# A change to a kernel

A Trainium2 kernel in Tile. Each change is traced through the code before it is run; then its result is given, and at the end why.

## The inputs

From the reference program:

~~~python
D_MODEL = 1024
BATCH = 1
SEQ = 256
DEPTH = 2
N_MEM = 256
EPS = 1e-6
NEG_INF = -1e30
Q_BLOCK = 128
DIFF_HEADS = 8
DIFF_QK_DIM = 64
DIFF_V_DIM = 2 * DIFF_QK_DIM
DIFF_QK_WIDTH = 2 * DIFF_HEADS * DIFF_QK_DIM
DIFF_WIDTH = DIFF_HEADS * DIFF_V_DIM
DIL_GROUPS = ((128, 1), (512, 4), (2048, 16))
N_DIL_GROUPS = len(DIL_GROUPS)
DIL_HEADS = 4
DIL_HEAD_DIM = 128
DIL_WIDTH = DIL_HEADS * DIL_HEAD_DIM
DIL_QKV_WIDTH = N_DIL_GROUPS * DIL_WIDTH
MEM_HEADS = 4
MEM_HEAD_DIM = 128
MEM_WIDTH = MEM_HEADS * MEM_HEAD_DIM
N_BRANCH = 3
REL_BUCKETS = 32
REL_MAX_DIST = 1024
N_BIAS_HEADS = DIFF_HEADS + N_DIL_GROUPS * DIL_HEADS
IN_SIZES = (DIFF_QK_WIDTH, DIFF_QK_WIDTH, DIFF_WIDTH, DIFF_WIDTH,
            DIL_QKV_WIDTH, DIL_QKV_WIDTH, DIL_QKV_WIDTH, DIL_WIDTH,
            MEM_WIDTH, MEM_WIDTH, N_BRANCH * D_MODEL)
N_IN = sum(IN_SIZES)
DEPTH_2 = 4
N_MIXERS = 3
HEAD_DIM = 64
RMS_EPS = 1e-6
SWA_Q_HEADS = D_MODEL // HEAD_DIM
SWA_KV_HEADS = SWA_Q_HEADS // 4
def setup_inputs(seed=0):
    out = dict(first_inputs(seed))
    for name, value in second_inputs(seed + 1).items():
        if name != "x":
            out[name + "_2"] = value
    return out
def setup_inputs(seed=0):
    import zlib
    import numpy as np
    out = dict(_drawn_inputs(seed))
    spreads = {}
    factors = {'g_norm': 3.313,
     'g_mem': 8.0,
     'swa_sinks_2': 8.0,
     'gla_b_gate_2': 5.036,
     'gla_head_norm_2': 5.271}
    for name, (base, spread) in spreads.items():
        noise = np.random.default_rng([zlib.crc32(name.encode()), seed]).standard_normal(out[name].shape)
        drawn = base * np.exp(spread * noise) if base else spread * noise
        out[name] = __import__('jax').numpy.asarray(drawn.astype(out[name].dtype))
    for name, factor in factors.items():
        out[name] = (out[name] * factor).astype(out[name].dtype)
    return out
~~~

## The kernel

This version passes the check below. Parts that the changes do not touch are left out, as marked.

~~~python
import math
from contextlib import ExitStack
import numpy as np
import concourse.bass as bass
import concourse.tile as tile
from concourse import mybir
from concourse._compat import with_exitstack
F32 = mybir.dt.float32
F32R = mybir.dt.float32r
U8 = mybir.dt.uint8
AF = mybir.ActivationFunctionType
ALU = mybir.AluOpType
AX = mybir.AxisListType
PSUM = bass.MemoryType.PSUM
D = 1024
T = 256
NKT = 8
DEPTH = 2
DEPTH_2 = 4
D_FF = 2816
NFF = D_FF // 128
EPS = 1e-6
NEG = -1e30
BIG = 3e38
DIL_SCALE = 128 ** -0.5
LAM_INIT = [0.8 - 0.6 * math.exp(-0.3 * l) for l in range(DEPTH)]
LEVELS = (32, 16, 8, 4, 2, 1)
HP = 400
SPLITS = 2
ADA_SPLITS = 4
ADA_SLABS = 225
PERM = np.concatenate([np.arange(0, T, 2), np.arange(1, T, 2)])
TE, TO = 256, 512
PV_GNORM, PV_GMEM, PV_GFIN = 0, 16, 32
PV_GAIN, PV_FIN2, PV_HN, PV_ADAB = 40, 104, 112, 114
PV_N = PV_ADAB + 4 * 48
def block1_columns():
    o = np.cumsum([0, 1024, 1024, 1024, 1024, 1536, 1536, 1536, 512, 512, 512, 3072])
    dq, dk, dv, dg, lq, lk, lv, lg, mq, mg, mgate = o[:11]
    units = []
    def r(a, n):
        return np.arange(a, a + n)
    for u in range(4):
        for base in (dq, dk):
            units.append(np.concatenate([r(base + m * 512 + u * 128, 128) for m in range(2)]))
        units.append(r(dv + u * 256, 256))
    for hp in range(2):
        for h in (2 * hp, 2 * hp + 1):
            t = [r(b + g * 512 + h * 128, 128) for b in (lq, lk) for g in range(3)]
            for i in range(0, 6, 2):
                units.append(np.concatenate(t[i:i + 2]))
# ... lines 52 to 58 left out
U_DIFF, U_DIL, U_MQ, U_DG, U_LG, U_MG, U_GATE = 0, 12, 30, 32, 36, 38, 40
SWA_ORDER = [8 * m + 4 * e + j for m in range(2) for j in range(4) for e in range(2)]
class Kern:
    def __init__(self, ctx, tc, a):
        self.ctx, self.tc, self.nc, self.a = ctx, tc, tc.nc, a
        nc = self.nc
        self.const = ctx.enter_context(tc.tile_pool(name="const", bufs=1))
        self.slab = ctx.enter_context(tc.tile_pool(name="slab", bufs=1))
        self.act = ctx.enter_context(tc.tile_pool(name="act", bufs=1))
        self.hp = ctx.enter_context(tc.tile_pool(name="hp", bufs=2))
        self.psms = ctx.enter_context(tc.tile_pool(name="psms", bufs=1, space=PSUM))
# ... lines 70 to 77 left out
    def uid(self, s):
        self.nuid += 1
        return f"{s}{self.nuid}"
    def ctile(self, shape, name, dt=F32):
        return self.const.tile(shape, dt, tag=name, name=name)
    def load_consts(self):
# ... lines 84 to 90 left out
        self.eps = self.ctile([128, 1], "eps")
        nc.gpsimd.memset(self.eps, EPS)
        self.ones = {}
        for n in (1024, 256, 128):
            t = self.ctile([128, 128], f"ones{n}")
            nc.gpsimd.memset(t, 1.0 / n)
            self.ones[n] = t
        craw = self.ctile([128, NKT], "craw")
# ... lines 99 to 101 left out
        self.onesr = self.ctile([128, 128], "onesr", F32R)
        nc.scalar.activation(self.onesr, self.ones[128], AF.Copy, scale=128.0)
        self.cact = self.ctile([128, NKT], "cact")
        nc.scalar.activation(self.cact, craw, AF.Exp, scale=-1.0)
        nc.vector.tensor_scalar(self.cact, self.cact, 1.0, None, ALU.add)
        nc.vector.reciprocal(self.cact, self.cact)
        nc.vector.tensor_mul(self.cact, self.cact, craw)
        self.sinks = self.ctile([128, 2 * 16], "sinks")
        nc.scalar.dma_start(self.sinks, bass.AP(a["sinks"].tensor, 0, [[0, 128], [1, 32]]))
        self.nsinks = self.ctile([128, 2 * 16], "nsinks")
        nc.vector.tensor_scalar(self.nsinks, self.sinks, -1.0, None, ALU.mult)
    def split(self, src, H, L):
        self.nc.scalar.copy(H, src)
        self.nc.vector.tensor_sub(L, src, H.bitcast(F32))
    def load_slab(self, dram):
        nc = self.nc
        raw = self.slab.tile([128, 2048], F32, tag="raw", name=self.uid("raw"), bufs=4)
        nc.sync.dma_start(raw, dram)
        parts = []
        for i in range(2):
            H = self.slab.tile([128, 1024], F32R, tag="wh", name=self.uid("wh"), bufs=4)
            L = self.slab.tile([128, 1024], F32R, tag="wl", name=self.uid("wl"), bufs=4)
            for q in range(SPLITS):
                n = 1024 // SPLITS
                c = slice(q * n, (q + 1) * n)
                self.split(raw[:, i * 1024 + q * n:i * 1024 + (q + 1) * n], H[:, c], L[:, c])
            parts.append((H, L))
        self.slab_count += 1
        while self.ada_steps < self.slab_count * 96 / ADA_SLABS:
            self.ada_steps += 1
            next(self.ada, None)
        return parts
    def ada_stream(self):
        nc, a = self.nc, self.a
        for i in range(DEPTH_2):
            m = self.ctile([128, 48], f"modc{i}")
            for g in range(3):
                acc = self.slab.tile([128, 2048], F32, tag="adaacc", name=self.uid("acc"), bufs=1)
                for kt in range(NKT):
                    raw = self.slab.tile([128, 2048], F32, tag="raw", name=self.uid("raw"), bufs=4)
                    nc.sync.dma_start(raw, a["ada"][i, g, kt])
                    for i2 in range(ADA_SPLITS):
                        n = 2048 // ADA_SPLITS
                        cs = slice(i2 * n, (i2 + 1) * n)
                        if kt == 0:
                            nc.vector.tensor_scalar(acc[:, cs], raw[:, cs], self.cact[:, 0:1], None,
                                                    ALU.mult)
                        else:
                            nc.vector.scalar_tensor_tensor(
                                acc[:, cs], raw[:, cs], self.cact[:, kt:kt + 1], acc[:, cs],
                                ALU.mult, ALU.add)
                    if kt < NKT - 1:
                        yield
                row = self.slab.tile([128, 512], F32, tag="adarow", name=self.uid("row"), bufs=1)
                for i2 in range(2):
                    H = self.slab.tile([128, 1024], F32R, tag="wh", name=self.uid("wh"), bufs=4)
                    L = self.slab.tile([128, 1024], F32R, tag="wl", name=self.uid("wl"), bufs=4)
                    self.split(acc[:, i2 * 1024:(i2 + 1) * 1024], H, L)
                    for n in range(2):
                        ps = self.psms.tile([128, 512], F32, tag="ms", name=self.uid("pd"))
                        cs = slice(n * 512, (n + 1) * 512)
                        nc.tensor.matmul(ps, self.onesr, H[:, cs], start=True, stop=False)
                        nc.tensor.matmul(ps, self.onesr, L[:, cs], start=False, stop=True)
                        r0 = 32 * (2 * i2 + n)
                        nc.scalar.copy(row[r0:r0 + 1, :], ps[r0:r0 + 1, :])
                mr = self.slab.tile([16, 128], F32, tag="adamr", name=self.uid("mr"), bufs=1)
                for n in range(4):
                    nc.scalar.dma_start(mr[4 * n:4 * n + 4, :], row[32 * n:32 * n + 1, :])
                if g < 2:
                    yield
                ps = self.psms.tile([128, 512], F32, tag="ms", name=self.uid("pd"))
                nc.tensor.transpose(ps[:, 0:16], mr, self.ident[:16, :16])
# ... lines 174 to 180 left out
    def finish_ada(self, i):
        while self.ada_done <= i:
            self.ada_steps += 1
            next(self.ada)
    def ps_main(self):
        return self.psum.tile([128, 512], F32, tag="m", name=self.uid("pm"), bufs=self.nm)
    def ps_out(self):
        return self.psum.tile([128, 512], F32, tag="o", name=self.uid("po"), bufs=1)
    def ps_att(self):
        return self.psum.tile([128, 512], F32, tag="a", name=self.uid("pa"), bufs=self.na)
    def mm3(self, out, wH, wL, xH, xL, start, stop, wfirst=True):
        nc = self.nc
        for i, (w, x) in enumerate(((wH, xH), (wL, xH), (wH, xL))):
            l, r = (w, x) if wfirst else (x, w)
            nc.tensor.matmul(out, l, r, start=start and i == 0, stop=stop and i == 2,
                             skip_group_check=True)
    def unit(self, dram, h, form, nkt=NKT):
        hH, hL = h
        parts = self.load_slab(dram)
        ps = self.ps_main()
        for hf in range(nkt // 4):
            H, L = parts[hf]
            for n in range(2):
                for k4 in range(4):
                    kt = hf * 4 + k4
                    st = kt == 0 and n == 0
                    sp = kt == nkt - 1
                    if form == "T":
                        c0 = k4 * 256 + n * 128
                        self.mm3(ps[:, n * 256:(n + 1) * 256], H[:, c0:c0 + 128],
                                 L[:, c0:c0 + 128], hH[:, kt, :], hL[:, kt, :], st, sp)
                    else:
                        c0 = k4 * 256
                        self.mm3(ps[:, n * 256:(n + 1) * 256], H[:, c0:c0 + 256],
                                 L[:, c0:c0 + 256], hH[:, kt, n * 128:(n + 1) * 128],
                                 hL[:, kt, n * 128:(n + 1) * 128], st, sp, wfirst=False)
        return ps
    def small_proj(self, wt, ncol, h, out):
        hH, hL = h
        H = self.act.tile([128, NKT, ncol], F32R, tag="swh", name=self.uid("swh"))
        L = self.act.tile([128, NKT, ncol], F32R, tag="swl", name=self.uid("swl"))
        self.split(wt, H, L)
        for kt in range(NKT):
            for i, (w, x) in enumerate(((H, hH), (L, hH), (H, hL))):
                self.nc.tensor.matmul(out, w[:, kt, :], x[:, kt, :],
                                      start=kt == 0 and i == 0, stop=kt == NKT - 1 and i == 2)
    def rstd_from(self, ps, n, out, bias=None):
        nc = self.nc
        nc.scalar.activation(out, ps, AF.Ln, bias=self.eps)
        if bias is None:
            nc.scalar.activation(out, out, AF.Exp, scale=-0.5)
        else:
            nc.scalar.activation(out, out, AF.Exp, scale=-0.5, bias=bias)
    def norm_begin(self, ms=None):
        self.ms = ms if ms is not None else self.psms.tile([128, 512], F32, tag="ms", name=self.uid("ms"))
        self.ms_pend = []
    def norm_feed(self, x, k, n=1, pool=True, gain=None, col=0):
        nc = self.nc
        for i in range(k, k + n):
            v = self.work.tile([128, T], F32, tag="sq1", name=self.uid("sq"), bufs=self.nsq)
            xi = x[:, (i - k) * T:(i - k + 1) * T]
            if gain is None:
                nc.scalar.activation(v, xi, AF.Square)
            else:
                nc.scalar.activation(v, xi, AF.Square, scale=gain[:, i:i + 1])
            if not pool:
                nc.tensor.matmul(self.ms[:, 0:T], self.ones[1024], v, start=i == 0, stop=i == NKT - 1)
            elif i < 6:
                if i == 0:
                    if col:
                        ssum = self.z()[:, 0:T]
                    else:
                        ssum = self.work.tile([128, T], F32, tag="ssum", name=self.uid("ssum"), bufs=1)
                    nc.gpsimd.tensor_copy(ssum, v)
                    self.ms_pend.append((ssum, col, len(self.ms_pend) == 0))
                else:
                    ssum = next(p[0] for p in self.ms_pend if p[1] == col)
                    nc.gpsimd.tensor_tensor(ssum, ssum, v, ALU.add)
            else:
                self.ms_pend.append((v, col, False))
    def norm_mm(self):
        for i, (v, col, first) in enumerate(self.ms_pend):
            self.nc.tensor.matmul(self.ms[:, col:col + T], self.ones[1024], v, start=first,
                                  stop=i == len(self.ms_pend) - 1, skip_group_check=True)
        self.ms_pend = []
    def norm_rstd(self):
        rstd = self.work.tile([128, T], F32, tag="rstd", name=self.uid("rstd"), bufs=1)
        self.rstd_from(self.ms[:, 0:T], T, rstd)
        return rstd
    def preload_ln(self, after):
        with self.tc.issue_after(after.ins):
            self.nc.scalar.preload_act_table_set("natural_log_exp_and_others")
    def hs_full(self):
        H = self.hp.tile([128, NKT, T + 2], F32R, tag="gH", name=self.uid("gH"))
        L = self.hp.tile([128, NKT, T], F32R, tag="gL", name=self.uid("gL"))
        return H, L
    def hs_pair(self):
        H, L = self.hs_full()
        return H[:, :, 0:T], L
    def u_begin(self, gain, shift=None):
        nc = self.nc
        H, L = self.hs_full()
        self.u, self.ugain, self.ushift = (H, L), gain, shift
        if shift is not None:
            nc.vector.tensor_copy(H[:, :, T], shift)
            nc.vector.tensor_sub(H[:, :, T + 1], shift, H[:, :, T].bitcast(F32))
    def u_feed(self, x, k, perm=False):
        nc = self.nc
        H, L = self.u[0][:, k, 0:T], self.u[1][:, k, :]
        if perm:
            x, H, L = self.eo(x), self.nat(H), self.nat(L)
        g = self.ugain[:, k:k + 1]
        nc.scalar.activation(H, x, AF.Identity, scale=g)
        nc.vector.scalar_tensor_tensor(L, x, g, H.bitcast(F32), ALU.mult, ALU.subtract)
    def eo(self, x):
        return x.rearrange("p (c i) -> p c i", c=2)
    def nat(self, x):
        return x.rearrange("p (i c) -> p c i", c=2)
    def u_unit(self, dram, banks, hook=None):
        parts = self.load_slab(dram)
        uH, uL = self.u
        nu = T if self.ushift is None else T + 2
        for hf in range(2):
            H, L = parts[hf]
            for n in range(2):
                for k4 in range(4):
                    kt = hf * 4 + k4
                    c = slice(k4 * 256 + n * 128, k4 * 256 + n * 128 + 128)
                    for i, (w, x) in enumerate(((H, uH[:, kt, 0:nu]), (L, uH[:, kt, 0:nu]), (H, uL[:, kt, :]))):
                        self.nc.tensor.matmul(banks[n][:, 0:nu if i < 2 else T], w[:, c], x,
                                              start=kt == 0 and i == 0, stop=kt == NKT - 1 and i == 2,
                                              skip_group_check=True)
            if hf == 0 and hook:
                hook()
        return banks
    def u_bias(self, ps):
        b = self.work.tile([128, 1], F32, tag="ub", name=self.uid("ub"), bufs=4)
        self.nc.vector.tensor_scalar(b, ps[:, T:T + 1], ps[:, T + 1:T + 2], None, ALU.add)
        return b
    def u_evac(self, banks, out, rstd):
        nc = self.nc
        for n, ps in enumerate(banks):
            o = out[:, n * T:(n + 1) * T]
            nc.vector.tensor_mul(o, ps[:, 0:T], rstd)
            nc.scalar.activation(o, o, AF.Identity, bias=self.u_bias(ps))
    def norm_split(self, *args, **kw):
        with self.tc.high_priority(offset=HP):
            return self.norm_split_(*args, **kw)
    def norm_split_(self, x, gain, shift=None, out=None, rstd=None):
# ... lines 330 to 332 left out
        H, L = out or self.hs_pair()
        for k in range(NKT):
            t = self.work.tile([128, T], F32, tag="hn", name=self.uid("hn"), bufs=2)
            xk = x[k // 2][:, (k % 2) * T:(k % 2 + 1) * T] if isinstance(x, list) else x[:, k, :]
            nc.vector.scalar_tensor_tensor(t, xk, gain[:, k:k + 1], rstd, ALU.mult, ALU.mult)
            if shift is None:
                self.split(t, H[:, k, :], L[:, k, :])
            else:
                s = shift[:, k:k + 1]
                nc.scalar.activation(H[:, k, :], t, AF.Identity, bias=s)
                nc.vector.scalar_tensor_tensor(L[:, k, :], t, s, H[:, k, :].bitcast(F32),
                                               ALU.add, ALU.subtract)
        return H, L
    def z(self, ps=None, tag="z", bufs=None, rev=0):
        t = self.zp.tile([128, 512], F32, tag=tag, name=self.uid(tag), bufs=bufs)
        if ps is not None:
            if rev:
                self.rev_copy(t[:, 0:rev], ps[:, 0:rev])
            if rev < 512:
                self.nc.scalar.copy(t[:, rev:], ps[:, rev:])
        return t
    def rev_copy(self, out, src):
        self.nc.scalar.copy(out.rearrange("p (b t) -> p b t", t=128)[:, :, ::-1],
                            src.rearrange("p (b t) -> p b t", t=128))
    def block1(self):
        nc, tc, a = self.nc, self.tc, self.a
        self.nm, self.na, self.nsq = 3, 3, 2
        with ExitStack() as ctx:
            self.psum = ctx.enter_context(tc.tile_pool(name="ps1", bufs=3, space=PSUM))
            self.hs = ctx.enter_context(tc.tile_pool(name="hs1", bufs=1))
            self.zp = ctx.enter_context(tc.tile_pool(name="z1", bufs=10))
            self.work = ctx.enter_context(tc.tile_pool(name="wk1", bufs=2))
            for l in range(DEPTH):
                self.mixer(l)
    def lambdas(self):
# ... lines 368 to 375 left out
        dots = self.ctile([128, DEPTH * 2], "lamdots")
        nc.vector.tensor_reduce(dots, prod.rearrange("p l i d -> p (l i) d"), AX.X, ALU.add)
        le = self.ctile([128, DEPTH, 2], "lamexp")
        nc.scalar.activation(le.rearrange("p l i -> p (l i)"), dots, AF.Exp)
        self.nlam = self.ctile([128, DEPTH], "nlam")
        for l in range(DEPTH):
            nc.vector.scalar_tensor_tensor(
                self.nlam[:, l:l + 1], le[:, l, 1:2], -LAM_INIT[l], le[:, l, 0:1],
                ALU.add, ALU.subtract)
        self.lnlam = []
        for l in range(DEPTH):
            t = self.ctile([128, 1], f"lnlam{l}")
            nc.gpsimd.memset(t, math.log(0.5 * (1.0 - LAM_INIT[l])))
            self.lnlam.append(t)
    def toeplitz(self):
        nc, a = self.nc, self.a
        rel = self.work.tile([35, 20], F32, tag="rel", name="rel", bufs=1)
# ... lines 393 to 395 left out
        bs = self.work.tile([20, 1], F32, tag="bsc", name="bsc", bufs=1)
# ... lines 397 to 404 left out
    def toep_load(self, h):
        t = self.work.tile([128, 258], F32, tag="toep", name=self.uid("toep"), bufs=3)
        parts = [(h, 0, 0, 128), (h, 255, 128, 129)] if h < 12 else \
            [(h, 0, 0, 128), (h + 4, 0, 128, 128)]
        for hh, off, c0, n in parts:
            self.nc.scalar.dma_start(
                t[:, c0:c0 + n], bass.AP(self.bias_dram, hh * 512 + off, [[1, 128], [1, n]]))
        return t
    def toep_view(self, tp, c):
        if c == 1:
            return tp[:, 0:256]
        return tp.rearrange("p (b w) -> p b w", b=2)[:, :, 0:128]
    def keys(self, k, c):
        if c == 0:
            return k
        return k.rearrange("p (b w) -> p b w", b=2)[:, ::-1, :]
    def stile(self):
        return self.work.tile([128, 512], F32, tag="s", name=self.uid("s"), bufs=3)
    def col(self, n, tag, bufs=4):
        return self.work.tile([128, n], F32, tag=tag, name=self.uid(tag), bufs=bufs)
    def pt_evac(self, ps, n=512, rev=False):
        t = self.work.tile([128, 512], F32, tag="pt", name=self.uid("pt"), bufs=2)
        if rev:
            self.rev_copy(t[:, 0:n], ps[:, 0:n])
        else:
            self.nc.scalar.copy(t[:, 0:n], ps[:, 0:n])
        return t
    def ttr(self, s, ps, bias, scale, mx, init=BIG):
        self.nc.vector.tensor_tensor_reduce(
            out=s, in0=ps, in1=bias, scale=-scale, scalar=init, op0=ALU.add, op1=ALU.min,
            accum_out=mx)
    def diff_pair(self, l, u, zq, zk, zv):
        nc = self.nc
        O = self.ps_out()
        for e in range(2):
# ... lines 440 to 442 left out
            for c in range(2):
                S = self.ps_att()
# ... lines 445 to 454 left out
                for m in range(2):
                    cols = slice(m * 256, (m + 1) * 256)
                    nc.scalar.activation(s[:, cols], s[:, cols], AF.Exp, scale=-1.0,
                                         bias=nm[:, m:m + 1], accum_out=den[:, m:m + 1])
                r = self.col(2, "r")
                nc.vector.reciprocal(r, den)
                nc.vector.tensor_scalar(s[:, 256:512], s[:, 256:512], r[:, 1:2],
                                        self.nlam[:, l:l + 1], ALU.mult, ALU.mult)
                nc.vector.scalar_tensor_tensor(s[:, 0:256], s[:, 0:256], r[:, 0:1], s[:, 256:512],
                                               ALU.mult, ALU.add)
                ss.append(s)
            PT = self.ps_att()
            for c, s in enumerate(ss):
                for b in range(2):
                    kc = c if b == 0 else 1 - c
                    nc.tensor.transpose(PT[:, kc * 256 + c * 128:kc * 256 + c * 128 + 128],
                                        s[:, b * 128:(b + 1) * 128], self.ident)
# ... lines 472 to 485 left out
    def dil_head(self, h, zqk, zv, O, e):
# ... lines 487 to 490 left out
        for c in range(2):
            own = slice(c * 128, c * 128 + 128)
            S = self.ps_att()
# ... lines 494 to 502 left out
            nc.vector.tensor_tensor(mm, nm[:, 0:1], nm[:, 1:2], ALU.min)
            nc.scalar.activation(s, s, AF.Exp, scale=-1.0, bias=mm, accum_out=den)
            r = self.col(1, "r")
            nc.vector.reciprocal(r, den)
            nc.vector.tensor_scalar(s, s, r, 0.5, ALU.mult, ALU.mult)
            ss.append(s)
        PTa, PTb = self.ps_att(), self.ps_att()
        for c, s in enumerate(ss):
            for b in range(2):
                kc = c if b == 0 else 1 - c
                nc.tensor.transpose(PTa[:, kc * 256 + c * 128:kc * 256 + c * 128 + 128],
                                    s[:, b * 128:(b + 1) * 128], self.ident)
# ... lines 515 to 527 left out
    def mem_head(self, q, k, v, O, e):
        nc = self.nc
        S = self.ps_att()
# ... lines 531 to 534 left out
        nc.vector.tensor_reduce(mx, S.rearrange("p (c k) -> p c k", c=2), AX.X, ALU.max)
        nc.vector.tensor_scalar(nm, mx, -DIL_SCALE, None, ALU.mult)
        s = self.stile()
        for c in range(2):
            cols = slice(c * 256, (c + 1) * 256)
            nc.scalar.activation(s[:, cols], S[:, cols], AF.Exp, scale=DIL_SCALE,
                                 bias=nm[:, c:c + 1], accum_out=den[:, c:c + 1])
        r = self.col(2, "r")
        nc.vector.reciprocal(r, den)
        PT = self.ps_att()
        for c in range(2):
            cols = slice(c * 256, (c + 1) * 256)
            nc.vector.tensor_scalar(s[:, cols], s[:, cols], r[:, c:c + 1], 0.5, ALU.mult, ALU.mult)
            for kc in range(2):
                nc.tensor.transpose(PT[:, kc * 256 + c * 128:kc * 256 + c * 128 + 128],
# ... lines 550 to 554 left out
    def gate_apply(self, ps, o, H, L):
        nc = self.nc
        t = self.work.tile([128, 512], F32, tag="gt", name=self.uid("gt"), bufs=2)
        nc.scalar.activation(t, ps, AF.Tanh, scale=0.5)
        nc.vector.scalar_tensor_tensor(t, t, 1.0, ps, ALU.add, ALU.mult)
        nc.vector.tensor_mul(t, t, o)
        self.split(t.rearrange("p (a b) -> p a b", a=2), H, L)
# ... lines 562 to 574 left out
    def mixer(self, l):
# ... lines 576 to 579 left out
        def mem_kv(mh):
            wkv = a["w_mem_kv"][l]
            mks.extend(self.z(self.unit(wkv[i], mh, "T"), "mkv", 4) for i in range(2))
            mvs.extend(self.z(self.unit(wkv[2 + i], mh, "N"), "mkv", 4) for i in range(2))
        if l == 0:
# ... lines 585 to 587 left out
            for k in range(4):
                self.norm_feed(self.xT[:, 2 * k:2 * k + 2, :].rearrange("p a b -> p (a b)"), 2 * k, 2,
                               pool=False)
        else:
            mem_kv(self.mh)
            self.ms = ms_x
        hloc = [self.hs.tile([128, NKT, T], F32R, tag=t, name=self.uid(t)) for t in ("hH", "hL")]
# ... lines 595 to 605 left out
        for hp in range(2):
# ... lines 607 to 612 left out
            def zv(e, g, kc, v=v):
                i = 3 * e + g
                c0 = kc * 256 + (i % 2) * 128
                return v[i // 2][:, c0:c0 + 128]
# ... lines 617 to 621 left out
            O = self.ps_out()
# ... lines 623 to 627 left out
        for hp in range(2):
            q = self.z(self.unit(win[U_MQ + hp], h, "T"))
            O = self.ps_out()
# ... lines 631 to 636 left out
        for j in range(4):
            mg = self.unit(win[U_GATE + j], h, "T")
            t = self.work.tile([128, 512], F32, tag="gt", name=self.uid("gt"), bufs=2)
            nc.scalar.activation(t, mg, AF.Tanh, scale=0.5)
            y = self.unit(a["w_br_diff"][l, j], ogd, "T")
            m = self.z(None, "mrg", 4)
            nc.vector.scalar_tensor_tensor(m, t, 1.0, y, ALU.add, ALU.mult)
            merged.append(m)
        mH, mL = self.hs_pair()
        for j in range(4):
            ts = []
            for b in range(2):
                mg = self.unit(win[U_GATE + 4 + 4 * b + j], h, "T")
                t = self.work.tile([128, 512], F32, tag="gt", name=self.uid("gt"), bufs=2)
                last = nc.scalar.activation(t, mg, AF.Tanh, scale=0.5)
                ts.append(t)
            parts = self.load_slab(a["w_br_x"][l, j])
            for b in range(2):
                H, L = parts[b]
                y = self.ps_main()
                for n in range(2):
                    for k4 in range(4):
                        c0 = k4 * 256 + n * 128
                        self.mm3(y[:, n * 256:(n + 1) * 256], H[:, c0:c0 + 128], L[:, c0:c0 + 128],
                                 ogx[0][:, 4 * b + k4, :], ogx[1][:, 4 * b + k4, :],
                                 k4 == 0 and n == 0, k4 == 3)
                nc.vector.scalar_tensor_tensor(ts[b], ts[b], 1.0, y, ALU.add, ALU.mult)
                nc.vector.tensor_add(merged[j], merged[j], ts[b])
            if j == 3:
                self.preload_ln(last)
            mv_ = merged[j].rearrange("p (a b) -> p a b", a=2)
            nc.scalar.activation(mH[:, 2 * j:2 * j + 2], mv_, AF.Copy, scale=0.5)
            nc.vector.scalar_tensor_tensor(mL[:, 2 * j:2 * j + 2], mv_, 0.5,
                                           mH[:, 2 * j:2 * j + 2].bitcast(F32),
                                           ALU.mult, ALU.subtract)
        last = l + 1 == DEPTH
        if not last:
            self.mh = self.mem_norm(l + 1)
        else:
            self.prep_layer(0)
            g = self.pv[:, PV_GFIN:PV_GFIN + 8]
            gg = self.ctile([128, 8], "gg")
            nc.vector.tensor_mul(gg, g, self.gp[:, 0:8])
            self.u_begin(gg, self.modc[0][:, 0:8])
        for j in range(4):
            ps = self.unit(a["w_out"][l, j], (mH, mL), "T")
            if j == 0:
                self.norm_begin()
            with self.tc.high_priority(offset=HP):
                for n in range(2):
                    k = 2 * j + n
                    xv = self.xT[:, k, :]
                    nc.vector.tensor_add(xv, ps[:, n * T:(n + 1) * T], xv)
                    self.norm_feed(xv, k)
                    if last:
                        self.norm_feed(xv, k, gain=g, col=T)
                        self.u_feed(xv, k, perm=True)
        if not last:
            self.norm_mm()
    def block2(self):
        nc, tc, a = self.nc, self.tc, self.a
        with ExitStack() as ctx:
            self.cm = ctx.enter_context(tc.tile_pool(name="cm", bufs=1))
            def cload(name, shape, src, dt=F32):
                t = self.cm.tile(shape, dt, tag=name, name=name)
                nc.scalar.dma_start(t, src)
                return t
            self.band = cload("band", [128, 384], a["mask_swa"])
            self.rcos = cload("rcos", [128, 2, 64], a["rope_cos"])
            self.rsin = cload("rsin", [128, 2, 64], a["rope_sin"])
# ... lines 707 to 714 left out
            for i in range(DEPTH_2):
                for half in range(2):
                    self.nm, self.na = (2, 4) if half == 0 else (3, 0)
                    self.nsq = 3
                    with ExitStack() as lctx:
                        self.psum = lctx.enter_context(
                            tc.tile_pool(name=f"ps2_{i}_{half}", bufs=2, space=PSUM))
                        self.zp = lctx.enter_context(tc.tile_pool(name=f"z2_{i}_{half}", bufs=1))
                        self.work = lctx.enter_context(tc.tile_pool(name=f"wk2_{i}_{half}", bufs=2))
                        (self.layer2a if half == 0 else self.layer2b)(i)
            with ExitStack() as lctx:
                self.nm, self.na = 2, 2
                self.psum = lctx.enter_context(tc.tile_pool(name="psf", bufs=2, space=PSUM))
                self.work = lctx.enter_context(tc.tile_pool(name="wkf", bufs=2))
                self.final()
    def final(self):
# ... lines 731 to 733 left out
        out = [self.work.tile([128, D], F32, tag=f"out{c}", name=f"out{c}", bufs=1) for c in range(2)]
        for k in range(NKT):
            t = self.work.tile([128, T], F32, tag="hn", name=self.uid("hn"), bufs=2)
            nc.vector.scalar_tensor_tensor(
                t, self.xT[:, k, :], self.pv[:, PV_FIN2 + k:PV_FIN2 + k + 1], rstd, ALU.mult, ALU.mult)
            ps = self.ps_att()
            for c in range(2):
                nc.tensor.transpose(ps[:, c * 128:(c + 1) * 128], t[:, c * 128:(c + 1) * 128], self.ident)
            for c in range(2):
                nc.scalar.copy(out[c][:, k * 128:(k + 1) * 128], ps[:, c * 128:(c + 1) * 128])
        for c in range(2):
            nc.sync.dma_start(self.a["out"][0, c * 128:(c + 1) * 128, :], out[c])
    def acc_banks(self, n=4):
        return [self.psum.tile([128, 512], F32, tag="acc", name=self.uid("acc"), bufs=4)
                for _ in range(n)]
    def kacc(self, banks, dram, xs, first, last, after=None):
        parts = self.load_slab(dram)
        for n in range(8):
            for i, (xH, xL) in enumerate(xs):
                H, L = parts[i]
                self.mm3(banks[n // 2][:, (n % 2) * 256:(n % 2) * 256 + 256],
                         H[:, n * 128:(n + 1) * 128], L[:, n * 128:(n + 1) * 128], xH, xL,
                         first and i == 0 and n % 2 == 0, last and i == 1)
            if after and n % 2 == 1:
                after(n - 1)
                after(n)
    def x_update(self, n, ps, g):
        xv = self.xT[:, n, :]
        if n == 0:
            self.norm_begin()
        with self.tc.high_priority(offset=HP):
            self.nc.vector.scalar_tensor_tensor(xv, ps, g[:, n:n + 1], xv, ALU.mult, ALU.add)
            if self.u:
                self.u_feed(xv, n)
            self.norm_feed(xv, n)
    def out_proj(self, w, o, g):
        for j in range(4):
            if j < 3:
                ps = self.unit(w[j], o, "T")
                ps = [ps[:, n * T:(n + 1) * T] for n in range(2)]
            else:
                ps = self.unit2(w[j], o)
            for n in range(2):
                self.x_update(2 * j + n, ps[n], g)
    def unit2(self, dram, h):
        parts = self.load_slab(dram)
        out = []
        for n in range(2):
            ps = self.ps_att()
            for kt in range(NKT):
                H, L = parts[kt // 4]
                c = slice((kt % 4) * 256 + n * 128, (kt % 4) * 256 + n * 128 + 128)
                self.mm3(ps[:, 0:T], H[:, c], L[:, c], h[0][:, kt, :], h[1][:, kt, :],
                         kt == 0, kt == NKT - 1)
            out.append(ps[:, 0:T])
        return out
    def prep_layer(self, i):
        nc = self.nc
        self.finish_ada(i)
        m = self.modc[i]
        gp = self.gp = self.ctile([128, 16], f"gp{i}")
        for s in range(2):
            nc.vector.scalar_tensor_tensor(
                gp[:, 8 * s:8 * s + 8], m[:, 24 * s + 8:24 * s + 16], 1.0,
                self.pv[:, PV_GAIN + 16 * i + 8 * s:PV_GAIN + 16 * i + 8 * s + 8], ALU.add, ALU.mult)
    def join(self):
        nc, gp, m = self.nc, self.gp, self.modc[0]
        with self.tc.high_priority(offset=HP):
            r1, r2, q = [self.work.tile([128, T], F32, tag=t, name=t, bufs=1) for t in ("jr1", "jr2", "jq")]
# ... lines 803 to 807 left out
            H, L = self.hs_pair()
            for k in range(NKT):
                t = self.work.tile([128, T], F32, tag="hx", name=self.uid("hx"), bufs=2)
                nc.vector.scalar_tensor_tensor(t, self.xT[:, k, :], self.pv[:, PV_GFIN + k:PV_GFIN + k + 1],
                                               r1, ALU.mult, ALU.mult)
                nc.gpsimd.tensor_copy(self.nat(self.xT[:, k, :]), self.eo(t))
                y = self.work.tile([128, T], F32, tag="hn", name=self.uid("hn"), bufs=2)
                nc.vector.scalar_tensor_tensor(y, t, gp[:, k:k + 1], r2, ALU.mult, ALU.mult)
                s = m[:, k:k + 1]
                Hk, Lk = self.nat(H[:, k, :]), self.nat(L[:, k, :])
                nc.scalar.activation(Hk, self.eo(y), AF.Identity, bias=s)
                nc.vector.scalar_tensor_tensor(Lk, self.eo(y), s, Hk.bitcast(F32), ALU.add, ALU.subtract)
        return (H, L), q
    def layer2a(self, i):
# ... lines 822 to 824 left out
        def first(dram):
            ps = self.u_unit(dram, [self.ps_att(), self.ps_att()], self.norm_mm)
            self.u = None
            if i == 0:
                h, rstd = self.join()
            else:
                with self.tc.high_priority(offset=HP):
                    rstd = self.norm_rstd()
                    h = self.norm_split_(self.xT, gp[:, 0:8], m[:, 0:8], rstd=rstd)
            return ps, rstd, h
# ... lines 835 to 837 left out
    def layer2b(self, i):
# ... lines 839 to 842 left out
        self.u = None
        with self.tc.high_priority(offset=HP):
            rstd = self.norm_rstd()
            h = self.norm_split_(self.xT, self.gp[:, 8:16], m[:, 24:32], rstd=rstd)
# ... lines 847 to 849 left out
        def upd(n):
            self.x_update(n, banks[n // 2][:, (n % 2) * 256:(n % 2) * 256 + 256], m[:, 40:48])
        def down(s):
            self.kacc(banks, a["w_down"][i, s], pend[s], s == 0, s == nslab - 1,
                      upd if s == nslab - 1 else None)
        for s in range(nslab):
            xs = []
            for jj in (2 * s, 2 * s + 1):
                t = self.work.tile([128, T], F32, tag="ft", name=self.uid("ft"), bufs=2)
                if jj == 0:
                    t2 = self.work.tile([128, T], F32, tag="hn", name=self.uid("hn"), bufs=2)
# ... lines 861 to 863 left out
                    nc.scalar.activation(t, t, AF.Silu, bias=b0)
                    nc.vector.scalar_tensor_tensor(t, t2, b1, t, ALU.add, ALU.mult)
                else:
                    ps = self.unit(a["w_gu"][i, jj], h, "T")
                    last = nc.scalar.activation(t, ps[:, 0:256], AF.Silu)
                    nc.vector.tensor_mul(t, t, ps[:, 256:512])
                H = self.work.tile([128, T], F32R, tag="fh", name=self.uid("fh"), bufs=6)
                L = self.work.tile([128, T], F32R, tag="fl", name=self.uid("fl"), bufs=6)
# ... lines 872 to 884 left out
    def zt(self, shape, tag, bufs=1, dt=F32):
        return self.zp.tile(shape, dt, tag=tag, name=self.uid(tag), bufs=bufs)
    def o_tiles(self):
        return self.hs_pair()
    def split_att(self, O, o, u):
        self.split(O.rearrange("p (a b) -> p a b", a=2), o[0][:, 2 * u:2 * u + 2], o[1][:, 2 * u:2 * u + 2])
    def head_attn(self, S, q, k, bias, init, s, nm, den):
        nc = self.nc
        nc.tensor.matmul(S[:, 0:128], q[:, 0:128], k[:, 0:128], start=True, stop=True)
        nc.tensor.matmul(S[:, 128:384], q[:, 128:256], k, start=True, stop=True)
        for c, cols in enumerate((slice(0, 128), slice(128, 384))):
            self.ttr(s[:, cols], S[:, cols], bias[:, cols], 0.125, nm[:, c:c + 1], init)
        for c, cols in enumerate((slice(0, 128), slice(128, 384))):
            nc.scalar.activation(s[:, cols], s[:, cols], AF.Exp, scale=-1.0, bias=nm[:, c:c + 1],
                                 accum_out=den[:, c:c + 1])
    def head_pv(self, s, r, v, O, e, o0):
        nc = self.nc
        PT = self.ps_att()
        for c, cols in enumerate((slice(0, 128), slice(128, 384))):
            nc.vector.tensor_scalar(s[:, cols], s[:, cols], r[:, c:c + 1], None, ALU.mult)
        for i in range(3):
            nc.tensor.transpose(PT[:, i * 128:(i + 1) * 128], s[:, i * 128:(i + 1) * 128], self.ident)
# ... lines 907 to 912 left out
    def rope(self, ps, out):
        nc = self.nc
        t = self.work.tile([128, 512], F32, tag="rt", name=self.uid("rt"), bufs=2)
# ... lines 916 to 927 left out
    def to_T(self, zn):
        PT = self.ps_att()
        zv = zn.rearrange("p (c x) -> p c x", c=2)
        for pp in range(2):
            for c in range(2):
                self.nc.tensor.transpose(PT[:, pp * 256 + c * 128:pp * 256 + c * 128 + 128],
                                         zv[:, c, pp * 128:(pp + 1) * 128], self.ident)
        t = self.zt([128, 512], "zT", bufs=3)
        self.nc.scalar.copy(t, PT)
        return t
    def swa(self, j, first):
# ... lines 939 to 947 left out
        PT = self.ps_att()
# ... lines 949 to 955 left out
        for u in range(4):
# ... lines 957 to 959 left out
            for pp in range(2):
                nm, den, r = self.col(4, "nm"), self.col(4, "den"), self.col(4, "r")
                hd = []
                for e in range(2):
                    hh = SWA_ORDER[4 * u + 2 * pp + e]
                    s = self.work.tile([128, 384], F32, tag="s", name=self.uid("s"), bufs=6)
# ... lines 966 to 981 left out
    def pair_pv(self, o, u, pp, hd, r):
        if pp == 0:
            self.O = self.ps_out()
        for e, (s, c0, zv) in enumerate(hd):
            self.head_pv(s, r[:, 2 * e:2 * e + 2],
                         lambda c: zv[:, c * 256 + c0:c * 256 + c0 + 64], self.O, e, pp * 256)
        if pp == 1:
            self.split_att(self.O, o, u)
    def fox(self, j, first):
# ... lines 991 to 997 left out
        z = self.zt([16, T], "fz")
        nc.vector.tensor_scalar(z, ps[:16, 0:T], bf, None, ALU.add)
        t = self.zt([16, T], "ft")
        nc.scalar.activation(t, z, AF.Abs)
        nc.scalar.activation(t, t, AF.Exp, scale=-1.0)
# ... lines 1003 to 1030 left out
        for u in range(4):
# ... lines 1032 to 1040 left out
            for pp in range(2):
                nm, den, r = self.col(4, "nm"), self.col(4, "den"), self.col(4, "r")
                hd = []
                for e in range(2):
                    hh = 4 * u + 2 * pp + e
                    s = self.work.tile([128, 384], F32, tag="s", name=self.uid("s"), bufs=6)
                    M = self.work.tile([128, 384], F32, tag="M", name=self.uid("M"), bufs=4)
# ... lines 1048 to 1062 left out
    def gla(self, j, first):
# ... lines 1064 to 1076 left out
        for c in range(2):
            zp = self.ps_att()
            nc.tensor.matmul(zp, aT[:, c * 128:(c + 1) * 128], wg, start=True, stop=True)
            t = self.work.tile([128, 512], F32, tag="gl", name=self.uid("gl"), bufs=2)
# ... lines 1081 to 1095 left out
        for u in range(2):
            nc.scalar.activation(qT[:, u * 512:(u + 1) * 512], self.unit(w[u], h, "T"), AF.Copy,
                                 scale=128 ** -0.5)
            if u:
                nc.scalar.copy(kT[:, 512:1024], self.unit(w[3], h, "T"))
        v = self.zt([128, 4, 512], "v")
        r = self.zt([128, 4, 512], "r")
        def vr_units():
            for u in range(4):
                yield nc.scalar.copy(v[:, u, :], self.unit(w[4 + u], h, "N"))
            for u in range(4):
                yield nc.scalar.copy(r[:, u, :], self.unit(w[8 + u], h, "T"))
# ... lines 1108 to 1110 left out
        def scores(X, Y):
            out = []
            for c in range(2):
                S = self.ps_att()
                for hh in range(4):
                    c0 = hh * 256 + c * 128
                    nc.tensor.matmul(S[:, hh * 128:(hh + 1) * 128], X[:, c0:c0 + 128],
                                     Y[:, c0:c0 + 128], start=True, stop=True)
                out.append(S.rearrange("p (h t) -> p h t", h=4))
            return out
# ... lines 1121 to 1123 left out
        for li, wd in enumerate(LEVELS):
            next(vr)
            E = self.work.tile([128, 1024], F32, tag="E", name=self.uid("E"), bufs=1)
            X = self.work.tile([128, 1024], F32, tag="X", name=self.uid("X"), bufs=1)
# ... lines 1128 to 1131 left out
            nc.scalar.activation(E, E, AF.Abs)
            nc.scalar.activation(E, E, AF.Exp, scale=-1.0)
            def half(t, s):
                return t.rearrange("p (n two w) -> p n two w", two=2, w=wd)[:, :, s, :]
# ... lines 1136 to 1145 left out
        E = self.work.tile([128, 1024], F32, tag="E", name=self.uid("E"), bufs=1)
# ... lines 1147 to 1150 left out
        nc.vector.tensor_mul(kT, kT, E)
        with self.tc.issue_after(last.ins):
            for u in range(4):
                last = nc.scalar.activation(r[:, u, :], r[:, u, :], AF.Silu)
        self.preload_ln(last)
        kd = self.work.tile([128, 1024], F32, tag="X", name=self.uid("kd"), bufs=1)
# ... lines 1157 to 1164 left out
        for n in range(3):
            c, p0 = n // 2, 64 * (n % 2)
            s = self.zt([128, 1024], ("bT", "st1", "st2")[n]).rearrange("p (h e) -> p h e", h=4)
            for hp in range(2):
                U = self.ps_att()
# ... lines 1170 to 1173 left out
                if n == 0:
                    nc.vector.tensor_copy(s[:, 2 * hp:2 * hp + 2, :].rearrange("p a b -> p (a b)"), U)
                else:
                    for e in range(2):
                        hh = 2 * hp + e
                        i0 = hh * 256 + n * 64 + 63
                        nc.vector.scalar_tensor_tensor(s[:, hh, :], st[-1][:, hh, :], eb[:, i0:i0 + 1],
                                                       U[:, e * 256:(e + 1) * 256], ALU.mult, ALU.add)
            st.append(s)
        ro = self.zt([128, 4, 512], "ro")
        for hp in range(2):
            ms = self.ps_att()
            for e in range(2):
                hh = 2 * hp + e
                O = self.ps_att()
# ... lines 1189 to 1202 left out
                sq = self.work.tile([128, 512], F32, tag="sq", name=self.uid("sq"), bufs=2)
# ... lines 1204 to 1207 left out
            rs = self.work.tile([128, 512], F32, tag="gl", name=self.uid("gl"), bufs=2)
            self.rstd_from(ms, 512, rs)
            for e in range(2):
                for et in range(2):
                    o = ro[:, 2 * hp + e, et * 256:(et + 1) * 256]
                    nc.vector.scalar_tensor_tensor(o, o, self.pv[:, PV_HN + et:PV_HN + et + 1],
                                                   rs[:, e * 256:(e + 1) * 256], ALU.mult, ALU.mult)
        o = self.o_tiles()
        for u in range(4):
# ... lines 1217 to 1220 left out
def fused_kernel(ctx, tc, a):
    k = Kern(ctx, tc, a)
    k.block1()
    k.block2()
def t5_bucket(rel):
    n = np.abs(rel)
    large = np.full(rel.shape, 8, np.int64)
    for i, e in enumerate(BUCKET_EDGES):
        large = np.where(n >= e, 9 + i, large)
    return np.where(rel > 0, 16, 0) + np.where(n < 8, n, large)
BUCKET_EDGES = (15, 27, 50, 91, 166, 305, 558)
# ... lines 1232 to 1263 left out
def units(w, width=256):
    *b, k, n = w.shape
    w = w.reshape(*b, k // 128, 128, n // width, width)
    nd = len(b)
    w = w.transpose(*range(nd), nd + 2, nd + 1, nd, nd + 3)
    return w.reshape(*b, n // width, 128, (k // 128) * width)
def kslabs(w):
    *b, k, n = w.shape
    w = w.reshape(*b, k // 256, 2, 128, n)
    nd = len(b)
    w = w.transpose(*range(nd), nd, nd + 2, nd + 1, nd + 3)
    return w.reshape(*b, k // 256, 128, 2 * n)
def colvec(v):
    v = v.reshape(-1, v.shape[-1] // 128, 128)
    return v.transpose(2, 0, 1).reshape(128, -1)
# ... lines 1279 to 1303 left out
    d["swa_wo"] = units(inp["swa_w_o_2"][:, qcols, :])
    gw = inp["gla_w_in_2"]
    d["gla_w"] = units(gw[:, :, :3072])
    d["gla_wa"] = gw[:, :, 3072:].reshape(-1, NKT, 128, 16).transpose(0, 2, 1, 3)
    d["gla_wg"] = np.concatenate([inp["gla_w_gate_up_2"], inp["gla_b_gate_2"][:, None, :]], 1)
    d["gla_wo"] = units(inp["gla_w_o_2"])
    fw = inp["fox_w_in_2"]
    fcols = np.concatenate([np.arange(b + 256 * u, b + 256 * u + 256)
                            for u in range(4) for b in (1024, 0, 2048)])
    d["fox_w"] = units(fw[:, :, fcols])
    d["fox_wf"] = fw[:, :, 3072:].reshape(-1, NKT, 128, 16).transpose(0, 2, 1, 3)
    d["fox_bf"] = inp["fox_b_f_2"].reshape(-1, 16, 1)
    d["fox_wo"] = units(inp["fox_w_o_2"])
    return {n: np.ascontiguousarray(v) for n, v in d.items()}
def build(nc, arrays):
    a = {}
    for n, v in arrays.items():
        a[n] = nc.dram_tensor(n, v.shape, mybir.dt.from_np(v.dtype), kind="ExternalInput").ap()
    a["scr_bias"] = nc.dram_tensor("scr_bias", (20, 512), F32).ap()
    a["scr_fox"] = nc.dram_tensor("scr_fox", (1, 16, T), F32).ap()
    a["out"] = nc.dram_tensor("out_0_dram", (1, T, D), F32, kind="ExternalOutput").ap()
    with tile.TileContext(nc) as tc:
        fused_kernel(tc, a)
def kernel(**inputs):
    import concourse.bacc as _bacc
    from concourse.bass_utils import run_bass_kernel_spmd as _run
    arrays = layout({n: np.asarray(v) for n, v in inputs.items()})
    nc = _bacc.Bacc("TRN2", target_bir_lowering=False, num_devices=1)
    build(nc, arrays)
    r = _run(nc, [arrays], core_ids=[0])
    return r.results[0]["out_0_dram"]
~~~

## The check

Each version is built for the chip and then run in the instruction-level simulator with its race detector on. The run must end, and the outputs must be finite and agree with the reference within bounds. A version can fail by a data race, a semaphore race, a deadlock, NaN or inf, wrong values, a read of memory that it has not written, or a refusal by the build. The simulator fills memory that was never written with NaN and refuses most reads of bytes that still belong to an earlier tile. Tile gives a tile its slot at its first write; tiles of one tag take their slots in the order in which the code first writes them, while other ready work may be reordered; a deadlock over slots is found when the kernel is built.

## Change 1, to the kernel above

~~~diff
--- before.py
+++ after.py
@@ -26,8 +26,12 @@
 LAM_INIT = [0.8 - 0.6 * math.exp(-0.3 * l) for l in range(DEPTH)]
 LEVELS = (32, 16, 8, 4, 2, 1)
 HP = 400
+HPX = 400
+HPW = 400
+ADA_POOL = 1
+TL = 1
 SPLITS = 2
-ADA_SPLITS = 4
+ADA_SPLITS = 2
 ADA_SLABS = 225
 PERM = np.concatenate([np.arange(0, T, 2), np.arange(1, T, 2)])
 TE, TO = 256, 512
@@ -143,13 +147,14 @@
                     for i2 in range(ADA_SPLITS):
                         n = 2048 // ADA_SPLITS
                         cs = slice(i2 * n, (i2 + 1) * n)
-                        if kt == 0:
-                            nc.vector.tensor_scalar(acc[:, cs], raw[:, cs], self.cact[:, 0:1], None,
-                                                    ALU.mult)
+                        dst = acc[:, cs] if kt == 0 else raw[:, cs]
+                        cc = self.cact[:, kt:kt + 1]
+                        if ADA_POOL == 1:
+                            nc.scalar.activation(dst, raw[:, cs], AF.Copy, scale=cc)
                         else:
-                            nc.vector.scalar_tensor_tensor(
-                                acc[:, cs], raw[:, cs], self.cact[:, kt:kt + 1], acc[:, cs],
-                                ALU.mult, ALU.add)
+                            nc.vector.tensor_scalar(dst, raw[:, cs], cc, None, ALU.mult)
+                        if kt:
+                            nc.gpsimd.tensor_tensor(acc[:, cs], acc[:, cs], raw[:, cs], ALU.add)
                     if kt < NKT - 1:
                         yield
                 row = self.slab.tile([128, 512], F32, tag="adarow", name=self.uid("row"), bufs=1)
@@ -682,7 +687,7 @@
             ps = self.unit(a["w_out"][l, j], (mH, mL), "T")
             if j == 0:
                 self.norm_begin()
-            with self.tc.high_priority(offset=HP):
+            with self.tc.high_priority(offset=HPW):
                 for n in range(2):
                     k = 2 * j + n
                     xv = self.xT[:, k, :]
@@ -761,7 +766,7 @@
         xv = self.xT[:, n, :]
         if n == 0:
             self.norm_begin()
-        with self.tc.high_priority(offset=HP):
+        with self.tc.high_priority(offset=HPX):
             self.nc.vector.scalar_tensor_tensor(xv, ps, g[:, n:n + 1], xv, ALU.mult, ALU.add)
             if self.u:
                 self.u_feed(xv, n)
@@ -1322,7 +1327,7 @@
     a["scr_bias"] = nc.dram_tensor("scr_bias", (20, 512), F32).ap()
     a["scr_fox"] = nc.dram_tensor("scr_fox", (1, 16, T), F32).ap()
     a["out"] = nc.dram_tensor("out_0_dram", (1, T, D), F32, kind="ExternalOutput").ap()
-    with tile.TileContext(nc) as tc:
+    with tile.TileContext(nc, schedule_with_timeline_sim=bool(TL)) as tc:
         fused_kernel(tc, a)
 def kernel(**inputs):
     import concourse.bacc as _bacc
~~~

### Trace

1. The hunks in order.
- Constants: `HPX = 400`, `HPW = 400`, `ADA_POOL = 1`, `TL = 1` are added, and `ADA_SPLITS` goes from 4 to 2.
- `ada_stream`: the product of one raw slab with `cact` moves from VectorE to ScalarE. For kt == 0 it goes into `acc`, otherwise in place into `raw`. For kt > 0 a GpSimd add puts `raw` into `acc`. Tags `adaacc` (bufs=1) and `raw` (bufs=4) are touched; no PSUM bank is.
- `mixer`: `high_priority(offset=HP)` becomes `HPW`.
- `x_update`: `HP` becomes `HPX`.
- `build`: `TileContext(nc)` gains `schedule_with_timeline_sim=bool(TL)`.

2. Names and values. `HPX`, `HPW`, `ADA_POOL` and `TL` are module-level and are used in methods and in `build`. Both new offsets are 400, as `HP = 400` is, so the two `high_priority` blocks keep their value. `if ADA_POOL == 1` takes the ScalarE arm; the VectorE arm is never built.

3. Slices with `ADA_SPLITS = 2`. n = 2048 // 2 = 1024. Trip i2 = 0 covers 0:1024 and i2 = 1 covers 1024:2048, so every column is covered. The old n was 512. `ADA_SPLITS` appears in the printed code only in this loop. Later the split reads `acc[:, i2 * 1024:(i2 + 1) * 1024]`; these coincide with the new slices.

4. The arithmetic.
- kt = 0: `dst = acc[:, cs]`, `cc = self.cact[:, 0:1]`, so acc = raw0·c0. `if kt:` is false, so no add follows.
- kt = 1: `dst = raw[:, cs]`, raw = raw1·c1, then acc = acc + raw.
- kt = 4: acc holds four products and takes the fifth.
- kt = 7: acc takes the eighth, with no yield after it.

The sum is the same as in the old `scalar_tensor_tensor` chain, apart from rounding the product to fp32 before the add. All tiles are F32, so the difference is of fp32 size, or nil if the old chain also rounded between stages. The order of summation is unchanged.

5. Is `activation(..., AF.Copy, scale=cc)` with a per-partition scale legal? The Trainium skill's page "ScalarE: Activation LUTs" says that ACTIVATE computes func(scale·in + bias), with scale and bias as immediates or `[128,1]` per-partition pointer operands. Copy with a non-unit immediate scale is already used, in `nc.scalar.activation(self.onesr, self.ones[128], AF.Copy, scale=128.0)`. A per-partition AP as scale is already used in `nc.scalar.activation(H, x, AF.Identity, scale=g)`. What is new is Copy together with an AP scale. Does Copy refuse an AP? The activation-tables page says that id 128 gets the back end's own Copy operand handling, but does not say that a pointer scale is dropped. In the printed code Copy takes no AP bias either; a restriction on a pointer bias would not matter here, since none is passed. No printed line shows that Copy rejects an AP scale, so a small doubt remains.

6. In-place ScalarE. `raw` is both source and destination with identical ranges, 1024 elements at step 1, and each element is written at the address it was read from. The kernel does this elsewhere, as in `nc.scalar.activation(t, t, AF.Silu, bias=b0)`. Is the table set affected? Copy is a filler function in every set, so no load is forced between Ln and Exp.

7. The GpSimd add. Operands are `acc` and `raw`, both from `self.slab`, which is opened without `space=PSUM` and is therefore SBUF. GpSimd may not touch PSUM, and it does not here. `nc.gpsimd.tensor_tensor(ssum, ssum, v, ALU.add)` is the same form with fp32 and in-place output. Core k of GpSimd serves its own 16 partitions, so consecutive adds on `acc` never read another core's partition. The operands start at partition 0.

8. Dependencies on `raw`. Writer: `nc.sync.dma_start(raw, a["ada"][i, g, kt])`. ScalarE then reads and writes it, GpSimd reads it, and the slot is released. Release depends on all accessors, so the DMA that next takes this slot waits for both GpSimd adds. Could the next DMA overwrite `raw` during an add? The generated release includes the GpSimd access, because it is an access to the tile like any other. Semaphores are produced by Tile for every such pair; none is written by hand here.

9. Dependencies on `acc`. kt = 0 is written by ScalarE, kt = 1..7 read and written by GpSimd, then `self.split` reads it: `self.nc.scalar.copy(H, src)` on ScalarE and `tensor_sub(L, src, ...)` on VectorE. All are tile accesses. With bufs=1, the next group's first write of `acc` is the ScalarE copy for kt = 0, which must wait until the previous group's `tensor_sub` and copy have read it.

10. Can that slot wait close a cycle? Take group g's kt = 7 trip. No yield follows; the code goes straight to `row`, H and L (tags `wh`, `wl`, bufs=4) and the matmuls. The next `acc` is first written only after those splits in program order: for g < 2 after `if g < 2: yield` and the rest of the body. The ScalarE instruction that takes the new `acc` slot waits for VectorE's `tensor_sub` on the old one. That sub needs H from ScalarE's copy, which is earlier in code order, and an `L` slot, which is released by matmuls of units already issued. Those matmuls wait on `raw` splits and PSUM banks from earlier code. No arc leads from the old sub to the new `acc` write.

Does ScalarE's in-order queue add one? The new multiply on ScalarE waits for its DMA into `raw`. That DMA waits for the earlier `raw` tile whose slot it takes: a slab whose readers are ScalarE copies and VectorE subs, or an ada slab whose last reader is GpSimd. The GpSimd adds wait only on ScalarE products and earlier adds. In written order these all precede. The scheduler picks ready work, so ScalarE's sequence could only be reordered along the dependency graph. The `raw` tag's order of first writes is unchanged: the DMA is still the first write, at the same line.

11. `issue_after`. `preload_ln` and the Silu block in `gla` add NoSync edges on ScalarE from a traced `last` to later instructions. The ada stream, with its new ScalarE work, runs inside `load_slab`, which `unit` calls, or inside `finish_ada`. In `gla` the block `with self.tc.issue_after(last.ins)` holds only `nc.scalar.activation(r[:, u, :], ..., AF.Silu)`, without `load_slab`, so no ada ScalarE instruction is bound there. In `preload_ln` only the preload is. Edges go to later-traced instructions, hence no cycle among these edges alone.

12. Is `cact` ready? It is written in `load_consts` by ScalarE Exp and VectorE `tensor_scalar`, `reciprocal` and `tensor_mul`; ScalarE now reads it across engines, an access that Tile records. `cc = self.cact[:, kt:kt + 1]` with kt at most 7 stays within `[128, NKT]`. The call order in `__init__` is partly left out, but the old code read the same columns at the same place.

13. Space. No tile is added, and no shape or bufs changes. SBUF and PSUM totals stand.

14. `schedule_with_timeline_sim=bool(TL)`. Is it a keyword of TileContext? The printed lines do not show its signature, and the Trainium skill does not say. By its name it chooses how instructions are ordered and timed, not what they do. A different order still follows the dependencies, with the semaphores placed after scheduling. What it can alter is the order of ready work, and so how long a write waits for a slot of the bufs=1 tags (`adaacc`, `adarow`, `adamr`, `ms`). Tiles of one tag are still first written in code order, which limits this. The `ms` bank is shared by `norm_begin` and `ada_stream`, and its sequence of allocations is unchanged, because `ada_steps` and the yields are as before.

15. Weighing. No access lacks an order, no value is altered, and all operands suit their engines. The riskiest new access is GpSimd's read of `raw` before its slot is refilled by DMA; the per-tile release on all accessors closes it. What remains is a deadlock over slots, then a refusal of the keyword or of Copy with a pointer scale; none is shown by a printed line. The forecast is a pass.

Verdict before the run: it passes the check (chance of passing: 80 in 100).

### Result

The version passed the check.

## Why change 1 passed

A near version was refused by the build:

~~~text
ValueError: I-356: Engine Pool is invalid for TensorScalarPtr instruction. Must be DVE. A scalar_tensor_tensor runs only on the Vector engine (DVE), and the compiler refuses the program. Use nc.vector.scalar_tensor_tensor
  line 605, in mixer: zv = self.z(self.unit(win[U_DIFF + 3 * u + 2], h, "N"))
  line 204, in unit: parts = self.load_slab(dram)
  line 136, in load_slab: next(self.ada, None)
  line 155, in ada_stream: eng.scalar_tensor_tensor(
~~~

From that version to this one:

~~~diff
--- before.py
+++ after.py
@@ -145,15 +145,15 @@
                     raw = self.slab.tile([128, 2048], F32, tag="raw", name=self.uid("raw"), bufs=4)
                     nc.sync.dma_start(raw, a["ada"][i, g, kt])
-                    eng = nc.gpsimd if ADA_POOL else nc.vector
                     for i2 in range(ADA_SPLITS):
                         n = 2048 // ADA_SPLITS
                         cs = slice(i2 * n, (i2 + 1) * n)
-                        if kt == 0:
-                            eng.tensor_scalar(acc[:, cs], raw[:, cs], self.cact[:, 0:1], None,
-                                                    ALU.mult)
+                        dst = acc[:, cs] if kt == 0 else raw[:, cs]
+                        cc = self.cact[:, kt:kt + 1]
+                        if ADA_POOL == 1:
+                            nc.scalar.activation(dst, raw[:, cs], AF.Copy, scale=cc)
                         else:
-                            eng.scalar_tensor_tensor(
-                                acc[:, cs], raw[:, cs], self.cact[:, kt:kt + 1], acc[:, cs],
-                                ALU.mult, ALU.add)
+                            nc.vector.tensor_scalar(dst, raw[:, cs], cc, None, ALU.mult)
+                        if kt:
+                            nc.gpsimd.tensor_tensor(acc[:, cs], acc[:, cs], raw[:, cs], ALU.add)
                     if kt < NKT - 1:
                         yield
~~~

The riskiest place is the ada accumulation, which moves off VectorE. The product becomes `nc.scalar.activation(dst, raw[:, cs], AF.Copy, scale=cc)`, and the Trainium skill's "ScalarE: Activation LUTs" allows a `[128,1]` pointer as scale. The sum becomes `nc.gpsimd.tensor_tensor(acc[:, cs], acc[:, cs], raw[:, cs], ALU.add)`, with both tiles from `self.slab`, hence SBUF, and the same form as the add on `ssum`.

The near version ran the fused step on GpSimd as `eng.scalar_tensor_tensor(...)`. The build refused it: "Engine Pool is invalid for TensorScalarPtr instruction. Must be DVE". That rule comes from the message. In the kernel before the change, `nc.vector` kept the same call legal. Here the operation is split into a ScalarE multiply and a plain two-tensor GpSimd add, so Pool never receives the forbidden instruction.

The values hold: kt = 0 writes `acc`, kt = 1 to 7 scale `raw` in place and add it, so eight products are summed. Two slices of 1024 cover 2048 columns. The GpSimd add reads `raw` as a tile access, so Tile's release makes the DMA that next takes its slot wait for it.

The trace in hindsight. The forecast was right. Steps 5 and 7 decided it: they matched the pointer scale to ScalarE and the two-tensor add to GpSimd in SBUF, the legality on which the near version failed. Steps 4, 8 and 10 closed values, slot reuse and deadlock. Steps 8 and 10 are too broad for the kt = 0 slab: ScalarE is its only reader and no GpSimd add touches it, so the DMA that next takes its slot waits for ScalarE there; the conclusion is unaffected. The pass settles the doubts of steps 5 and 14 for this builder: Copy took a pointer scale, the keyword `schedule_with_timeline_sim` was accepted, and the build found no deadlock over slots. Step 12 leaned on the partly left-out `__init__`, and step 14 guessed the keyword's meaning from its name. Behaviour on a chip: not run.

To carry over. When accumulation moves from VectorE to GpSimd, check each instruction form against the new engine: here the build refused `scalar_tensor_tensor` on Pool but took a ScalarE scaled copy followed by a GpSimd `tensor_tensor` add on SBUF tiles.
